# Gated transformer layer with two windowed attention branches, in token blocks

A Trainium2 kernel in raw Bass, and a series of changes to it. Each change is traced through the code, then its result is given.

The kernel takes 4096 tokens in eight blocks of 512; every engine walks the same list `PLAN`, first for block 0, then in a `Fori`, then for block 7. SP loads weights and activations and swaps rotary rows by DMA, ACT makes the high halves of split operands and copies PSUM out, Pool makes the low weight halves and applies the rotary factors, DVE normalises and shapes scores, and PE runs all products and transposes. Semaphores that count over blocks order the engines. SBUF regions serve in turn: `rows` shares `y_hi`, and `xt`, `pre` and `y_lo` share one region. Transposed probabilities pass through `probs_t`, a ring of four slots whose order `check_ring` asserts.

## The inputs

The reference program's inputs, by name, type and shape:

~~~text
x: float32 [1, 4096, 1024]
norm_g: float32 [1, 1024]
w_in: float32 [1, 1024, 5376]
a_sinks: float32 [1, 8]
b_rel_bias: float32 [1, 8, 257]
w_br_a: float32 [1, 512, 1024]
w_br_b: float32 [1, 512, 1024]
gate_bias: float32 [1, 2, 1024]
w_out: float32 [1, 1024, 1024]
final_g: float32 [1024]
~~~

## The kernel

This version passes the check below. Parts that the changes do not touch are left out, as marked.

~~~python
import concourse.bass as bass
from concourse import mybir
import numpy as np
FP32 = mybir.dt.float32
FP32R = mybir.dt.float32r
BF16 = mybir.dt.bfloat16
ALU = mybir.AluOpType
ACT = mybir.ActivationFunctionType
AX = mybir.AxisListType
P = 128
D = 1024
KT = D // P
SEQ = 4096
BLK = 512
TT = BLK // P
NBLK = SEQ // BLK
HD = 64
HALF_ROT = HD // 8
PAIRS = 4
SETS = 2 * PAIRS
CHUNK = 64
A_KEYS = 2 * P
B_KEYS = 5 * P
B_HALF = B_KEYS // 2
BACK = B_KEYS // P - 1
NEG = -1e30
EPS = 1e-5
SCALE = HD ** -0.5
ORDER = [0, 4, 1, 5, 2, 6, 3, 7]
POS = {s: n for n, s in enumerate(ORDER)}
A_TURNS = [[(0, 0), (1, 0)], [(0, 1), (1, 1)], [(0, 2), (1, 2)], [(0, 3), (1, 3), (0, -1), (1, -1)]]
B_TURNS = [[(0, -1)], [(1, -1)], [(0, 0)], [(1, 0)], [(0, -2)], [(1, -2)], [(0, 1)], [(1, 1)],
           [(0, -3), (1, -3)], [(0, 2), (1, 2)], [(0, -4), (1, -4), (0, 3), (1, 3)]]
A_BURSTS = [[0], [1], [2], [3, -1]]
B_BURSTS = [[-1], [0], [-2], [1], [-3], [2], [-4, 3]]
A_OUT = (0, 1, 1, 0)
B_OUT = (0, 1, 0, 1, 0, 0, 1, 0, 0, 1, 0)
RING = 4
def turns_of(s):
    return A_TURNS if s < PAIRS else B_TURNS
def bursts_of(s):
    return A_BURSTS if s < PAIRS else B_BURSTS
def queries_of(s, j):
    back = 1 if s < PAIRS else BACK
    t0, t1 = max(j, 0), min(TT - 1, j + back)
    return t0, t1 - t0 + 1
def segments(s, u, first):
    out, col = [], 0
    for hh, j in turns_of(s)[u]:
        if first and j < 0:
            continue
        t0, n = queries_of(s, j)
        out.append((hh, j, t0, n, col))
        col += n * P
    assert col <= BLK
    return out
def weight_tiles():
    names = "k0 q0 v0 k4 q4 z0 q1 z4 k5 q5 z1 q2 z5 k6 q6 z2 q3 z6 k7 q7 z3 z7"
    tiles = [("vt", kk) for kk in range(O_TILES)] + [(t[0], int(t[1])) for t in names.split()]
    for d in range(AHEAD):
        tiles += [("ga", d), ("gb", d)]
    for d in range(KT):
        tiles.append(("br", d))
        if d + AHEAD < KT:
            tiles += [("ga", d + AHEAD), ("gb", d + AHEAD)]
    return tiles + [("o", e) for e in range(KT)]
AHEAD = 3
HALVES = 2
O_TILES = KT // HALVES
V_BANK = 1
SQUARED_AT = (4, 5, 8, 10)
SPREAD_AT = 12
BROADCAST_AT = 17
NORMED_AT = 18
TILES = weight_tiles()
NW = len(TILES)
assert NW % 2 == 0 and len(set(TILES)) == NW
O_BANKED = 2
A_BEATS = "T0 F G T1 V0 F H D T2 V1 S0 F E0 T3 V2 F S1 V3 F E1 F F S2 F E2 F F S3 F E3 F"
B_BEATS = "F T0 F G T1 F H D T2 V0 F T3 F T4 V1 S0 F T5 E0 F T6 V2 S1 F T7 E1 F T8 V3 S2 F T9 E2 V4 S3 T10 F E3 V5 F V6"
BEATS_QUARTERS = 12
NORM_AFTER = 4
EARLY = 1
ROW_PARTS = 4
SPLIT_AT = (3, 1)
KEPT = range(PAIRS - 1, SETS)
QUARTERS = 4
def block_plan():
    plan = []
    def tile(name, n):
        i = TILES.index((name, n))
        return [[("mm", i, c)] for c in range(QUARTERS - 1)] + [[("mm", i, QUARTERS - 1), ("job", name, n)]]
    def tiles(first, last):
        return [g for t in TILES[TILES.index(first):TILES.index(last) + 1] for g in tile(*t)]
    q, v, k4 = tile("q", 0), tile("v", 0), tile("k", 4)
    lead = [[("mm", n, c)] for n in range(O_TILES) for c in range(QUARTERS)]
    lead[0] = [("claim_v",), *lead[0]]
    lead[-1] = [*lead[-1], ("v_out",)]
    lead += [*tile("k", 0), q[0], [*q[1], ("rope_in_k", 0)], q[2], [("rope_k", 0), *q[3]],
             v[0], [*v[1], ("rope_in", 0)], v[2], [("rope", 0), *v[3]], [("turn_v", 0), *k4[0]], *k4[1:], *tile("q", 4)]
    for t in range(TT):
        at_ = QUARTERS * O_TILES + 15 + t
        lead[at_] = [("scores", 0, t), *lead[at_], ("exps", 0, t)]
        lead[2 * t + 1] = [*lead[2 * t + 1], ("square", t)]
        lead[2 * t + 7] = [*lead[2 * t + 7], ("finish", t)]
        lead[2 * t + 11] = [*lead[2 * t + 11], ("store", t)]
    for steps in lead:
        plan += steps
    fill = tiles(("z", 0), ("gb", AHEAD - 1))
    first_fill = TILES.index(("z", 0))
    for i in range(first_fill, TILES.index(("gb", AHEAD - 1)) + 1):
        name, s = TILES[i]
        at_ = QUARTERS * (i - first_fill + 1)
        if name == "q" and s < PAIRS:
# ... lines 115 to 200 left out
PLAN = block_plan()
def check_plan():
    assert [step[1] for step in PLAN if step[:1] == ("mm",) and step[2] == 0] == list(range(NW))
USES_ACC = ("job", "turn_v", "norm")
check_plan()
def numbered(steps, kinds):
    return {step: n for n, step in enumerate(s for s in steps if s[0] in kinds)}
BRANCH = (("job", "ya"), ("job", "yb"))
JOB = numbered([s for s in PLAN if s[:2] not in BRANCH], USES_ACC)
NJOB = len(JOB)
# ... lines 211 to 233 left out
WHERE, ON_BANK = accumulators()
ROPE_NO = numbered(PLAN, ("rope_k", "rope"))
NROPE = PAIRS + 1
KEEP_NO = numbered(PLAN, ("keep_k", "keep_v"))
NKEEP = len(KEEP_NO)
NUNIT = 2 * SETS * TT
NTILE = SETS * TT
def turn_table(first):
    no, on = {}, [0, 0]
    for step in PLAN:
        if step[0] == "turn_p" and segments(step[1], step[2], first):
            engine = (A_OUT if step[1] < PAIRS else B_OUT)[step[2]]
            on[engine] += 1
            no[step[1:]] = (len(no), engine, on[engine])
    assert len(no) % RING == 0
    return no, on
FIRST_TURN, FIRST_ON = turn_table(True)
TURN, TURN_ON = turn_table(False)
def turns_for(s, v, first):
    table = FIRST_TURN if first else TURN
    return [(s, u) for u in range(len(turns_of(s)))
            if (s, u) in table and any(j in bursts_of(s)[v] for _, j, *_ in segments(s, u, first))]
def check_ring():
    for first, table in ((True, FIRST_TURN), (False, TURN)):
        done, at_ = {}, {}
        for i, step in enumerate(PLAN):
            if step[0] == "values":
                for turn in turns_for(step[1], step[2], first):
                    done[turn] = i
            elif step[0] == "turn_p":
                at_[step[1:]] = i
        order = list(table)
        for k, turn in enumerate(order):
            assert k < RING or done[order[k - RING]] < at_[turn], (first, turn)
check_ring()
def program(nc, x, x_t, w, near, far, sinks, norm_g, final_g, gate_b, rope_tab, eye, out):
    off = [(nc.sbuf_base + 63) // 64 * 64]
    def at(name, shape, dt, offset):
        return nc.alloc_sbuf_tensor_at(name, shape, dt, offset=offset)
    def sb(name, shape, dt=FP32):
        size = int(np.prod(shape[1:])) * (2 if dt == BF16 else 4)
        here = off[0]
        off[0] += (size + 63) // 64 * 64
        return at(name, shape, dt, here)
# ... lines 278 to 294 left out
    y_lo = sb("y_lo", [P, SETS, BLK], FP32R)
    rows = at("rows", [P, TT, D], FP32, y_at)
    xt = at("xt", [P, KT, BLK], FP32, y_at + 4 * KT * BLK)
    m_at = off[0]
    m_hi = sb("m_hi", [P, KT, BLK], FP32R)
    m_lo = sb("m_lo", [P, KT, BLK], FP32R)
    probs_b = [at(f"probs_b{i}", [P, TT, B_KEYS], FP32, m_at + 4 * TT * B_KEYS * i) for i in range(2)]
    pt_at = m_at + 8 * TT * B_KEYS
    probs_t = [at(f"probs_t{i}", [P, BLK], FP32, pt_at + 4 * BLK * i) for i in range(RING)]
    pa_at = pt_at + 4 * BLK * RING
    assert pa_at + 4 * TT * A_KEYS <= off[0]
    y_lo_at = y_at + 4 * SETS * BLK
    pre = at("pre", [P, BLK], FP32, y_lo_at + 4 * BLK * 3)
    bias = sb("bias", [P, 9, A_KEYS])
    x_in0_at = off[0]
    x_in = [sb("x_in0", [P, D]), at("x_in1", [P, D], FP32, q_at)]
    probs_a = [at("probs_a0", [P, TT, A_KEYS], FP32, pa_at), at("probs_a1", [P, TT, A_KEYS], FP32, x_in0_at)]
    g_in = sb("g_in", [P, KT])
    g_out = sb("g_out", [P, D])
    cs = sb("cs", [P, 2, BLK])
    th = sb("th", [P, 2 * AHEAD, BLK])
    gate = sb("gate", [P, BLK])
    part_at = off[0]
    part = sb("part", [P, BLK])
    turned = at("turned", [P, BLK], FP32, part_at)
    whole_at = off[0]
    whole = sb("whole", [P, BLK])
    spread = at("spread", [P, TT, P], FP32, whole_at)
    ident = sb("ident", [P, P])
    rot = sb("rot", [P, BLK])
    far_sb = sb("far_sb", [P, 8])
    sink_sb = sb("sink_sb", [P, 8])
    gb_raw = sb("gb_raw", [P, 2 * KT])
    gb_half = sb("gb_half", [P, 2 * KT])
    sums = sb("sums", [P, 2, 2 * TT])
    negm = sb("negm", [P, 2, 2 * TT])
    mx = sb("mx", [P, 2])
    esink = sb("esink", [P, 2 * TT])
    den = sb("den", [P, 2 * TT])
    rden = sb("rden", [P, 2 * TT])
    ssq = sb("ssq", [P, 2, TT])
    var = sb("var", [P, 2, TT])
# ... lines 337 to 339 left out
    acc = [nc.alloc_psum_tensor(f"acc{i}", [P, BLK], FP32) for i in range(2)]
    sc = [nc.alloc_psum_tensor(f"sc{i}", [P, 2, BLK], FP32) for i in range(2)]
    ps_pt = nc.alloc_psum_tensor("ps_pt", [P, BLK], FP32)
    ps_o = nc.alloc_psum_tensor("ps_o", [P, BLK], FP32)
# ... lines 344 to 367 left out
    v_used = sem("v_used")
    v_out = [sem("v_out_act"), sem("v_out_dve")]
    o_full = sem("o_full")
    rows_added = sem("rows_added")
    scores_full = sem("scores_full")
    scores_shaped = sem("scores_shaped")
    max_ready = sem("max_ready")
    neg_ready = sem("neg_ready")
    probs_ready = sem("probs_ready")
    pt_full = sem("pt_full")
    pt_out = [sem("pt_out_act"), sem("pt_out_dve")]
    pair_valued = sem("pair_valued")
    rope_swapped = sem("rope_swapped")
    rope_cos = sem("rope_cos")
    rope_sin = sem("rope_sin")
    rope_done = sem("rope_done")
    cs_in = sem("cs_in")
    z_tanh = sem("z_tanh")
    sink_exp = sem("sink_exp")
    den_ready = sem("den_ready")
    rden_ready = sem("rden_ready")
    rows_ready = sem("rows_ready")
    y_whole = sem("y_whole")
    y_hi_done = sem("y_hi_done")
    y_done = sem("y_done")
    m_whole = sem("m_whole")
    m_hi_done = sem("m_hi_done")
    m_done = sem("m_done")
# ... lines 396 to 411 left out
    N_CONSTS = 5
    ADDED = HALVES * TT - O_BANKED
    def x_tile(b, t):
        return rows[:, t, :] if isinstance(b, int) and b == 0 else x_in[t % 2][:, :]
    def xt_part(i):
        return slice(i * (KT // 2), (i + 1) * (KT // 2))
    def half_tile(half):
        return slice(half * (KT // 2) * P, (half + 1) * (KT // 2) * P)
    def split_at(step):
        half = SPLIT_AT.index(step[2])
        return step[1] + 2 - half, half
    def wait_full(eng, b, step):
        eng.wait_ge(acc_full, b * NJOB + (JOB[step] + 1))
    def wait_freed(eng, b, step):
        bank_, k = WHERE[step]
        eng.wait_ge(acc_free[bank_], b * ON_BANK[bank_] + (k + 1))
    def bank(step):
        return acc[WHERE[step][0]]
    def free(step):
        return acc_free[WHERE[step][0]]
    def tile_no(b, s, t):
        return b * NTILE + (POS[s] * TT + t)
    def unit(b, s, t, hh):
        return b * NUNIT + (POS[s] * 2 * TT + 2 * t + hh)
    def score_tile(s, hh, t):
        if s < PAIRS:
            return sc[hh][:, t % 2, 0:A_KEYS]
        return sc[hh][:, :, 0:B_HALF]
    def weights_of(s, hh, t):
        return (probs_a if s < PAIRS else probs_b)[hh][:, t, :]
    def head_no(s, hh):
        return s + PAIRS * hh if s < PAIRS else 2 * (s - PAIRS) + hh
    def a_begin(first, t):
        return P if first and t == 0 else CHUNK
    def wait_tile_loaded(eng, b, n):
        eng.wait_ge(w_in[n % 2], 16 * (b * (NW // 2) + (n // 2 + 1)))
    def early_half(n):
        name, idx = TILES[n]
        return name != "br" and not (name == "o" and idx % O_TILES == O_TILES - 1)
    NEARLY = sum(early_half(n) for n in range(NW))
    def wait_tile_used(eng, b, n, half):
# ... lines 453 to 455 left out
        if name == "br":
            eng.wait_ge(y_full, b * (2 * KT) + (2 * idx + half + 1))
        elif half == 0 and early_half(n):
            eng.wait_ge(w_half_used, b * NEARLY + (sum(early_half(i) for i in range(n)) + 1))
        elif name == "vt":
            eng.wait_ge(v_used, b * O_TILES + (idx + 1))
        elif name == "o":
            part_, kk = divmod(idx, O_TILES)
            if kk == O_TILES - 1:
                eng.wait_ge(o_full, b * (HALVES * TT) + TT * (part_ + 1))
            else:
                eng.wait_ge(o_used, b * (KT - HALVES) + (part_ * (O_TILES - 1) + kk + 1))
        else:
            wait_full(eng, b, ("job", name, idx))
    def wait_rows(eng, b):
        eng.wait_ge(rows_added, (b + 1) * ADDED)
        for t in range(O_BANKED):
            wait_freed(eng, b, ("claim_o", t))
    def turned_by(b, turn):
        if isinstance(b, int) and b == 0:
            return FIRST_TURN[turn][0] + 1
        return b * len(TURN) + (TURN[turn][0] + 1 + len(FIRST_TURN) - len(TURN))
    def turn_wait(eng, b, turn):
        if isinstance(b, int) and b == 0:
            _, engine, n = FIRST_TURN[turn]
            eng.wait_ge(pt_out[engine], n)
        else:
            _, engine, n = TURN[turn]
            eng.wait_ge(pt_out[engine], b * TURN_ON[engine] + (n + FIRST_ON[engine] - TURN_ON[engine]))
    def ring(first, turn):
        return probs_t[(FIRST_TURN if first else TURN)[turn][0] % RING]
    def wait_kept(eng, b, kind, s):
        eng.wait_ge(kept, (b - 1) * NKEEP + (KEEP_NO[(kind, s)] + 1))
    def blocks(eng, body):
        body(0, True, False)
        with eng.Fori(1, NBLK - 1) as b:
            body(b, False, False)
        body(NBLK - 1, False, True)
    blk = nc.Block()
    with blk as block:
        @block.sync
        def _(sp):
            def load_w(b, n):
                if n >= NW:
                    b, n = b + 1, n - NW
                g = b * NW + n
                if not (isinstance(b, int) and g < 2):
                    sp.wait_ge(w_split, 2 * g - 2)
                sp.dma_start(w_raw[n % 2][:, :], w[n]).then_inc(w_in[n % 2], 16)
            def load_x(b, t):
                sp.dma_start(x_in[t % 2][:, :], x[bass.ds(b * BLK + t * P, P), :]).then_inc(x_came[t % 2], 16)
            def load_xt(b, i):
                sp.dma_start(xt[:, xt_part(i), :],
                             x_t[bass.ds(b, 1), :, xt_part(i), :].rearrange("a p k t -> (a p) k t")).then_inc(xt_in[i], 16)
            def load_rows(b, part_):
                c = slice(part_ * (D // ROW_PARTS), (part_ + 1) * (D // ROW_PARTS))
                sp.dma_start(rows[:, :, c],
                             x[bass.ds(b * BLK, BLK), c].rearrange("(t p) d -> p t d", p=P)).then_inc(rows_in[part_], 16)
            def swap(b, step):
                wait_freed(sp, b, step)
                for h0 in (0, HD):
                    for to, src in ((h0, h0 + HALF_ROT), (h0 + HALF_ROT, h0)):
                        sp.dma_start(rot[to:to + HALF_ROT, :], pre[src:src + HALF_ROT, :]).then_inc(rope_swapped, 16)
            def store(b, t):
                sp.wait_ge(o_done, b * TT + (t + 1))
                sp.dma_start(out[bass.ds(b * BLK + t * P, P), :], rows[:, t, :]).then_inc(out_sent, 16)
            for t in range(TT):
                sp.dma_start(rows[:, t, :], x[t * P:(t + 1) * P, :]).then_inc(first_x_in[t], 16)
            sp.dma_start(g_in[:, :], norm_g).then_inc(norm_in, 16)
            sp.dma_start(ident[:, :], eye).then_inc(ident_in, 16)
            load_w(0, 0)
            for i in range(2):
                sp.dma_start(xt[:, xt_part(i), :], x_t[0][:, xt_part(i), :]).then_inc(xt_in[i], 16)
            load_w(0, 1)
            for dst, src in ((g_out[:, :], final_g), (bias[:, 0:8, :], near), (far_sb[:, :], far),
                             (sink_sb[:, :], sinks), (gb_raw[:, :], gate_b)):
                sp.dma_start(dst, src).then_inc(consts_in, 16)
            sp.dma_start(cs[:, :, :], rope_tab[0]).then_inc(cs_in, 16)
            sp.wait_ge(zeroed, 6)
            def body(b, first, last):
                for step in PLAN:
                    if step[0] == "mm" and step[2] == 0 and not (last and step[1] + 2 >= NW):
                        load_w(b, step[1] + 2)
                    elif step[0] == "job" and step[1] in ("k", "q") and step[2] < PAIRS:
                        swap(b, step)
                    elif step == ("scores", ORDER[-1], 0) and not last:
                        sp.wait_ge(rope_done, (b + 1) * NROPE)
                        sp.dma_start(cs[:, :, :], rope_tab[bass.ds(b + 1, 1)].rearrange("a p c t -> (a p) c t")).then_inc(cs_in, 16)
                    elif step[0] == "fetch_x" and not last:
                        t = step[1]
                        if t == 0:
                            sp.wait_ge(y_full, b * (2 * KT) + 2 * KT)
                        elif t >= 2:
                            sp.wait_ge(x_ssq, (b + 1) * TT + (t - 1))
                        load_x(b + 1, t)
                    elif step[0] == "fetch_xt" and not last:
                        load_xt(b + 1, step[1])
                    elif step[0] == "fetch_rows":
                        if step[1] == 0:
                            sp.wait_ge(y_full, b * (2 * KT) + 2 * KT)
                        load_rows(b, step[1])
                    elif step[0] == "store" and not first:
                        store(b - 1, step[1])
            blocks(sp, body)
            for t in range(TT):
                store(NBLK - 1, t)
            sp.wait_ge(out_sent, 16 * TT * NBLK)
        @block.gpsimd
        def _(pool):
            def hold(semaphore, count):
                pool.wait_ge(semaphore, count)
                pool.sem_inc(pool_waited, 1)
            pool.memset(mhalf[:, :], -0.5).then_inc(zeroed, 1)
            pool.memset(k_a[:, 0:P], 0.0).then_inc(zeroed, 1)
            pool.memset(v_a[:, 0, :], 0.0).then_inc(zeroed, 1)
            pool.memset(k_b[:, :, 0:BLK], 0.0).then_inc(zeroed, 1)
            pool.memset(v_b[:, 0:TT, :], 0.0).then_inc(zeroed, 1)
            pool.memset(rot[:, :], 0.0).then_inc(zeroed, 1)
            pool.wait_ge(zeroed, 6)
            def rsqrt(which, t, n, got, got_count, mid, done, count):
                hold(got, got_count)
                pool.tensor_scalar(var[:, which, t:t + n], ssq[:, which, t:t + n], 1.0 / D, EPS,
                                   ALU.mult, ALU.add).then_inc(mid, 1)
                hold(mid, count)
                pool.tensor_tensor(rstd[:, which, t:t + n], var[:, which, t:t + n], mhalf[:, 0:n],
                                   ALU.pow).then_inc(done, 1)
            def rsqrt_x(b):
                rsqrt(0, 0, TT, x_ssq, (b + 1) * TT, x_var, x_rstd, b + 1)
            def rsqrt_row(b, t):
                rsqrt(1, t, 1, o_ssq, b * TT + (t + 1), o_var, o_rstd, b * TT + (t + 1))
            def split_lo(b, n, half):
                if n >= NW:
                    b, n = b + 1, n - NW
                c = half_tile(half)
                pool.wait_ge(w_hi_done, b * (2 * NW) + (2 * n + half + 1))
                pool.tensor_tensor(w_lo[n % 2][:, c], w_raw[n % 2][:, c], w_hi[n % 2][:, c].bitcast(FP32),
                                   ALU.subtract).then_inc(w_split, 1)
            def roped(step):
                return k_a[:, P:P + BLK] if step[0].endswith("_k") else q[POS[step[1]] % 2][:, :]
            rsqrt_x(0)
            for half in range(3):
                split_lo(0, half // 2, half % 2)
            def body(b, first, last):
                for step in PLAN:
                    if step[0] == "mm" and step[2] in SPLIT_AT:
                        n, half = split_at(step)
                        if not (last and n >= NW):
                            split_lo(b, n, half)
                    elif step[0] == "keep_k" and not last:
                        s = step[1]
                        hold(scores_full, tile_no(b, s, TT - 1) + 1)
                        if s < PAIRS:
                            pool.tensor_copy(k_a[:, 0:P], k_a[:, BLK:BLK + P]).then_inc(kept, 1)
                        else:
                            pool.tensor_copy(k_b[:, s - PAIRS, 0:BLK], k_b[:, s - PAIRS, BLK:2 * BLK]).then_inc(kept, 1)
                    elif step[0] == "keep_v" and not last:
                        s = step[1]
                        hold(pair_valued, b * SETS + (POS[s] + 1))
                        if s < PAIRS:
                            pool.tensor_copy(v_a[:, 0, :], v_a[:, TT, :]).then_inc(kept, 1)
                        else:
                            c = (s - PAIRS) * P
                            pool.tensor_copy(v_b[:, 0:TT, c:c + P], v_b[:, TT:2 * TT, c:c + P]).then_inc(kept, 1)
                    elif step[0] in ("rope_in", "rope_in_k"):
                        job_ = ("job", "k" if step[0] == "rope_in_k" else "q", step[1])
                        bank_, k = WHERE[job_]
                        hold(acc_free[bank_], b * ON_BANK[bank_] + (k + 1))
                        if step[0] == "rope_in_k" and not first:
                            hold(kept, (b - 1) * NKEEP + (KEEP_NO[("keep_k", PAIRS - 1)] + 1))
                        pool.wait_ge(cs_in, 16 * (b + 1))
                        pool.tensor_tensor(roped(step), pre[:, :], cs[:, 0, :], ALU.mult).then_inc(rope_cos, 1)
                    elif step[0] in ("rope", "rope_k"):
                        no = ROPE_NO[step]
                        hold(rope_cos, b * NROPE + (no + 1))
                        pool.wait_ge(rope_swapped, b * (64 * NROPE) + 64 * (no + 1))
                        pool.tensor_tensor(rot[:, :], rot[:, :], cs[:, 1, :], ALU.mult).then_inc(rope_sin, 1)
                        pool.wait_ge(rope_sin, b * NROPE + (no + 1))
                        pool.tensor_tensor(roped(step), roped(step), rot[:, :], ALU.add).then_inc(rope_done, 1)
                    elif step[0] == "next_rstd" and not last:
                        rsqrt_x(b + 1)
                    elif step[0] == "finish" and not first:
                        rsqrt_row(b - 1, step[1])
            blocks(pool, body)
            for t in range(TT):
                rsqrt_row(NBLK - 1, t)
        @block.tensor
        def _(pe):
            pe.wait_ge(ident_in, 16)
            def claim(b, step):
                bank_, k = WHERE[step]
                if not (isinstance(b, int) and b == 0 and k == 0):
                    pe.wait_ge(acc_free[bank_], b * ON_BANK[bank_] + k)
            def wait_both(b, *jobs):
                early, late = sorted(jobs, key=lambda j: WHERE[j][1])
                wait_freed(pe, b, late)
                if WHERE[early][0] != WHERE[late][0]:
                    wait_freed(pe, b, early)
            def claim_with(b, step, source):
                claim(b, step)
                if WHERE[source][0] != WHERE[step][0]:
                    wait_freed(pe, b, source)
            def turn_rstd(b):
                pe.wait_ge(x_spread, b + 1)
                if not (isinstance(b, int) and b == 0):
                    pe.wait_ge(rows_added, (b - 1) * ADDED + 1)
                for t in range(TT):
                    mm = pe.transpose(ps_rstd[:, t * P:(t + 1) * P], spread[:, t, :], ident[:, :])
                mm.then_inc(rstd_turned, 1)
            turn_rstd(0)
            pe.wait_ge(zeroed, 6)
            def token_products(b, n, c):
                half, kk = divmod(TILES[n][1], O_TILES)
# ... lines 668 to 694 left out
            def value_columns(b, first, n, c):
                kk = TILES[n][1]
                if c % 2 == 0:
                    pe.wait_ge(w_split, b * (2 * NW) + (2 * n + c // 2 + 1))
                    pe.wait_ge(h_done, b * KT + (2 * kk + c // 2 + 1))
                if n == 0 and c == 0 and not first:
                    pe.wait_ge(rows_added, (b - 1) * ADDED + TT)
# ... lines 702 to 715 left out
            def products(b, first, n, c):
# ... lines 717 to 724 left out
                if branch and c % 2 == 0 and not (first and idx == 0):
                    pe.wait_ge((ya_read, yb_read)[c // 2], b * KT + idx)
                elif c == 0 and not branch:
                    claim(b, ("job", name, idx))
# ... lines 729 to 744 left out
                elif c == 1:
                    mm.then_inc(w_half_used, 1)
            def scores(b, first, s, t):
                n = POS[s]
                a_branch = s < PAIRS
# ... lines 750 to 759 left out
                if t == 0:
                    if a_branch:
                        pe.wait_ge(rope_done, b * NROPE + (s + 2))
                        if not first:
                            wait_kept(pe, b, "keep_k", PAIRS - 1)
                    else:
                        wait_both(b, ("job", "k", s), ("job", "q", s))
                        if not first:
                            wait_kept(pe, b, "keep_k", s)
# ... lines 769 to 802 left out
            def values(b, first, s, v):
# ... lines 804 to 807 left out
                if js[0] == every[0]:
                    if s < PAIRS:
                        wait_freed(pe, b, ("turn_v", 0))
                    else:
                        for engine in range(2):
                            pe.wait_ge(v_out[engine], (2 - engine) * b + (2 - engine))
                    if not first:
                        wait_kept(pe, b, "keep_v", max(s, PAIRS - 1))
                    if not (first and POS[s] == 0):
                        pe.wait_ge(y_whole, b * SETS + POS[s])
# ... lines 818 to 831 left out
                if js[-1] == every[-1]:
                    mm.then_inc(pair_valued, 1)
            def turn_four(b, step, src):
                for c in range(4):
                    mm = pe.transpose(bank(step)[:, c * P:(c + 1) * P], src[:, c * P:(c + 1) * P], ident[:, :])
                mm.then_inc(acc_full, 1)
            def body(b, first, last):
                for step in PLAN:
                    kind = step[0]
# ... lines 841 to 861 left out
        def _(act):
            def split_hi(b, n, half):
                if n >= NW:
                    b, n = b + 1, n - NW
                c = half_tile(half)
                wait_tile_loaded(act, b, n)
                if not (isinstance(b, int) and b == 0 and n < 2):
                    wait_tile_used(act, b, n - 2, half)
                act.activation(w_hi[n % 2][:, c], w_raw[n % 2][:, c], ACT.Copy).then_inc(w_hi_done, 1)
            def square_x(b, t):
                if isinstance(b, int) and b == 0:
                    act.wait_ge(first_x_in[t], 16)
                else:
                    act.wait_ge(x_came[t % 2], 16 * ((b - 1) * (TT // 2) + (t // 2 + 1)))
                if t:
                    act.wait_ge(x_ssq, b * TT + t)
                act.activation(junk[:, :], x_tile(b, t), ACT.Square,
                               accum_out=ssq[:, 0, t:t + 1]).then_inc(x_ssq, 1)
            def square_row(b, t):
                if t == 0:
                    wait_rows(act, b)
                else:
                    act.wait_ge(o_ssq, b * TT + t)
                act.activation(junk[:, :], rows[:, t, :], ACT.Square,
                               accum_out=ssq[:, 1, t:t + 1]).then_inc(o_ssq, 1)
            def h_part(b, k):
                act.wait_ge(x_normed, b * KT + (k + 1))
                act.activation(h_hi[:, k, :], xt[:, k, :], ACT.Copy).then_inc(h_hi_done, 1)
            for t in range(TT):
                square_x(0, t)
            for half in range(2):
                split_hi(0, 0, half)
            for k in range(KT):
                h_part(0, k)
            split_hi(0, 1, 0)
            def job_done(b, first, step):
                name, idx = step[1:]
                ps = bank(step)[:, :]
                wait_full(act, b, step)
                if name in ("k", "q") and idx < PAIRS:
                    no = ROPE_NO[("rope_k" if name == "k" else "rope", idx)]
                    if not (first and no == 0):
                        act.wait_ge(rope_done, b * NROPE + no)
                    act.activation(pre[:, :], ps, ACT.Copy,
                                   scale=SCALE if name == "q" else 1.0).then_inc(free(step), 1)
                elif name == "k":
                    if not first:
                        wait_kept(act, b, "keep_k", idx)
                    act.activation(k_b[:, idx - PAIRS, BLK:2 * BLK], ps, ACT.Copy).then_inc(free(step), 1)
                elif name == "q":
                    act.activation(q[POS[idx] % 2][:, :], ps, ACT.Copy, scale=SCALE).then_inc(free(step), 1)
                elif name == "v":
                    act.activation(turned[:, :], ps, ACT.Copy).then_inc(free(step), 1)
                elif name == "z":
                    act.activation(th[:, 0, :], ps, ACT.Tanh, scale=0.5).then_inc(z_tanh, 1)
                elif name in ("ga", "gb"):
                    i = ("ga", "gb").index(name)
                    if name == "ga" and idx == 0:
                        wait_freed(act, b, ("job", "z", ORDER[-1]))
                    act.activation(th[:, 2 * (idx % AHEAD) + i, :], ps, ACT.Tanh, scale=0.5,
                                   bias=gb_half[:, i * KT + idx:i * KT + idx + 1]).then_inc(free(step), 1)
            def body(b, first, last):
                for step in PLAN:
                    kind = step[0]
# ... lines 926 to 929 left out
                    elif kind == "v_out":
                        act.wait_ge(v_used, (b + 1) * O_TILES)
                        if not first:
                            wait_kept(act, b, "keep_v", SETS - 1)
                        for t in (0, 2):
                            act.activation(v_b[:, TT + t, :], ps_v[t], ACT.Copy).then_inc(v_out[0], 1)
                    elif kind == "merge_hi":
                        d = step[1]
                        act.wait_ge(m_whole, b * KT + (d + 1))
                        act.activation(m_hi[:, d, :], whole[:, :], ACT.Copy, scale=0.5).then_inc(m_hi_done, 1)
                    elif kind == "job" and step[1] not in ("ya", "yb"):
                        job_done(b, first, step)
# ... lines 942 to 951 left out
                    elif kind == "turn_p":
                        turn, parts = step[1:], segments(*step[1:], first)
                        if parts and TURN[turn][1] == 0:
                            n = sum(part_[3] for part_ in parts) * P
                            act.wait_ge(pt_full, turned_by(b, turn))
                            act.activation(ring(first, turn)[:, 0:n], ps_pt[:, 0:n], ACT.Copy).then_inc(pt_out[0], 1)
                    elif kind == "sink" and step[1] < PAIRS:
                        s = step[1]
# ... lines 960 to 965 left out
                    elif kind == "gate":
                        s = step[1]
                        act.wait_ge(y_whole, b * SETS + (POS[s] + 1))
                        if s == ORDER[0] and not first:
                            act.wait_ge(out_sent, b * (16 * TT))
                        act.activation(y_hi[:, s, :], whole[:, :], ACT.Copy).then_inc(y_hi_done, 1)
                    elif kind == "next_square" and not last:
                        square_x(b + 1, step[1])
# ... lines 974 to 981 left out
        def _(dve):
            def spread_rstd(b):
                dve.wait_ge(x_rstd, b + 1)
                if not (isinstance(b, int) and b == 0):
                    dve.wait_ge(m_done, b * KT)
                dve.tensor_scalar(spread[:, :, :], rstd[:, 0, :].unsqueeze(2).to_broadcast([P, TT, P]), 1.0, None,
                                  ALU.mult).then_inc(x_spread, 1)
            def norm_x(b, k):
                if k == 0:
                    dve.wait_ge(rstd_turned, b + 1)
                if k % (KT // 2) == 0:
                    dve.wait_ge(xt_in[k // (KT // 2)], 16 * (b + 1))
                dve.scalar_tensor_tensor(out=xt[:, k, :], in0=xt[:, k, :], scalar=g_in[:, k:k + 1],
                                         in1=ps_rstd[:, :], op0=ALU.mult, op1=ALU.mult).then_inc(x_normed, 1)
            def h_rest(b, k):
                dve.wait_ge(h_hi_done, b * KT + (k + 1))
                dve.tensor_tensor(h_lo[:, k, :], xt[:, k, :], h_hi[:, k, :].bitcast(FP32),
                                  ALU.subtract).then_inc(h_done, 1)
            def next_h(b, k):
                norm_x(b, k)
                if k:
                    h_rest(b, k - 1)
                if k == KT - 1:
                    h_rest(b, k)
            def finish(b, t):
                dve.wait_ge(o_rstd, b * TT + (t + 1))
                dve.scalar_tensor_tensor(out=rows[:, t, :], in0=rows[:, t, :], scalar=rstd[:, 1, t:t + 1],
                                         in1=g_out[:, :], op0=ALU.mult, op1=ALU.mult).then_inc(o_done, 1)
            spread_rstd(0)
            dve.wait_ge(norm_in, 16)
            for k in range(KT):
                next_h(0, k)
            dve.wait_ge(consts_in, 16 * N_CONSTS)
            dve.tensor_scalar(gb_half[:, :], gb_raw[:, :], 0.5, None, ALU.mult).then_inc(c_dve, 1)
            for h in range(8):
                dve.tensor_scalar(bias[:, h, :], bias[:, h, :], far_sb[:, h:h + 1], None,
# ... lines 1018 to 1023 left out
            def shape_scores(b, first, s, t, hh):
# ... lines 1025 to 1031 left out
                else:
# ... lines 1033 to 1041 left out
                    tab, dst = bias[:, head_no(s, hh), c:A_KEYS], s_[:, 1, near0 + c:B_HALF]
                dve.tensor_tensor(dst, dst, tab, ALU.add).then_inc(scores_shaped, 1)
            def row_max(b, s, t, hh):
                n, c = POS[s], 2 * t + hh
                nm = negm[:, n % 2, c:c + 1]
                dve.wait_ge(scores_shaped, unit(b, s, t, hh) + 1)
                if s >= PAIRS:
                    dve.tensor_reduce(nm, score_tile(s, hh, t), AX.XY, ALU.max, negate=True).then_inc(neg_ready, 1)
                    return
                head = head_no(s, hh)
                dve.tensor_reduce(mx[:, hh:hh + 1], score_tile(s, hh, t)[:, CHUNK:A_KEYS], AX.X, ALU.max).then_inc(max_ready, 1)
                dve.wait_ge(max_ready, b * (NUNIT // 2) + (n // 2 * 2 * TT + c + 1))
                dve.tensor_scalar(nm, mx[:, hh:hh + 1], sink_sb[:, head:head + 1], -1.0,
                                  ALU.max, ALU.mult).then_inc(neg_ready, 1)
            def job_done(b, first, step):
                name, idx = step[1:]
                if name == "z":
                    n = POS[idx]
                    dve.wait_ge(z_tanh, b * SETS + (n + 1))
                    if n >= 2:
                        wait_freed(dve, b, ("norm", ORDER[n - 2]))
                    elif n == 1 and not first:
                        dve.wait_ge(o_ssq, b * TT)
                    dve.scalar_tensor_tensor(out=z[n % 2][:, :], in0=th[:, 0, :], scalar=1.0,
                                             in1=bank(step)[:, :],
                                             op0=ALU.add, op1=ALU.mult).then_inc(free(step), 1)
                elif name in ("ya", "yb"):
                    i = ("ya", "yb").index(name)
                    wait_freed(dve, b, ("job", ("ga", "gb")[i], idx))
                    dve.wait_ge(y_full, b * (2 * KT) + (2 * idx + i + 1))
                    dst = (part, gate)[i]
                    dve.scalar_tensor_tensor(out=dst[:, :], in0=th[:, 2 * (idx % AHEAD) + i, :], scalar=1.0,
                                             in1=ps_y[i],
                                             op0=ALU.add, op1=ALU.mult).then_inc((ya_read, yb_read)[i], 1)
                    if i:
                        dve.wait_ge(ya_read, b * KT + (idx + 1))
                        dve.wait_ge(yb_read, b * KT + (idx + 1))
                        dve.tensor_tensor(whole[:, :], part[:, :], gate[:, :], ALU.add).then_inc(m_whole, 1)
            def body(b, first, last):
                for step in PLAN:
                    kind = step[0]
# ... lines 1083 to 1100 left out
                    elif kind == "v_out":
                        dve.wait_ge(v_used, (b + 1) * O_TILES)
                        if not first:
                            wait_kept(dve, b, "keep_v", SETS - 1)
# ... lines 1105 to 1175 left out
def kernel(x, norm_g, w_in, a_sinks, b_rel_bias, w_br_a, w_br_b, gate_bias, w_out, final_g):
# ... lines 1177 to 1183 left out
    def columns(name, n):
        if name in ("ga", "gb"):
            return starts[name] + n * P + np.arange(P)
        if n >= PAIRS:
            return starts[name + "b"] + (n - PAIRS) * P + np.arange(P)
        if name in ("k", "v"):
            return starts[name + "a"] + np.arange(P)
        return starts[name + "a"] + a_ch[n * P:(n + 1) * P]
# ... lines 1192 to 1223 left out
    args = {n: nc.dram_tensor(n, a.shape, mybir.dt.from_np(a.dtype), kind="ExternalInput").ap()
            for n, a in arrays.items()}
    args["out"] = nc.dram_tensor("out", (SEQ, D), FP32, kind="ExternalOutput").ap()
# ... lines 1227 to 1230 left out
~~~

## The check

Each version is built for the chip and then run in the instruction-level simulator with its race detector on. The run must end, and the outputs must be finite and agree with the reference within bounds. A version can fail by a data race (a PSUM bank conflict among them), a semaphore race, a deadlock, NaN or inf, wrong values, a read of memory that it has not written, or a refusal by the build. The simulator fills memory that was never written with NaN and refuses most reads of bytes that still belong to an earlier tile.

## Change 1, to the kernel above

~~~diff
--- before.py
+++ after.py
@@ -304,7 +304,7 @@
     pa_at = pt_at + 4 * BLK * RING
     assert pa_at + 4 * TT * A_KEYS <= off[0]
     y_lo_at = y_at + 4 * SETS * BLK
-    pre = at("pre", [P, BLK], FP32, y_lo_at + 4 * BLK * 3)
+    pre = [at(f"pre{i}", [P, BLK], FP32, y_lo_at + 4 * BLK * n) for i, n in enumerate((3, 6))]
     bias = sb("bias", [P, 9, A_KEYS])
     x_in0_at = off[0]
     x_in = [sb("x_in0", [P, D]), at("x_in1", [P, D], FP32, q_at)]
@@ -321,7 +321,7 @@
     whole = sb("whole", [P, BLK])
     spread = at("spread", [P, TT, P], FP32, whole_at)
     ident = sb("ident", [P, P])
-    rot = sb("rot", [P, BLK])
+    rot = [sb("rot0", [P, BLK]), at("rot1", [P, BLK], FP32, y_lo_at + 4 * BLK * 7)]
     far_sb = sb("far_sb", [P, 8])
     sink_sb = sb("sink_sb", [P, 8])
     gb_raw = sb("gb_raw", [P, 2 * KT])
@@ -377,9 +377,10 @@
     pt_full = sem("pt_full")
     pt_out = [sem("pt_out_act"), sem("pt_out_dve")]
     pair_valued = sem("pair_valued")
-    rope_swapped = sem("rope_swapped")
+    rope_swapped = [sem(f"rope_swapped{i}") for i in range(2)]
     rope_cos = sem("rope_cos")
     rope_sin = sem("rope_sin")
+    rot_zeroed = sem("rot_zeroed")
     rope_done = sem("rope_done")
     cs_in = sem("cs_in")
     z_tanh = sem("z_tanh")
@@ -512,10 +513,11 @@
                 sp.dma_start(rows[:, :, c],
                              x[bass.ds(b * BLK, BLK), c].rearrange("(t p) d -> p t d", p=P)).then_inc(rows_in[part_], 16)
             def swap(b, step):
+                i = ROPE_NO[("rope_k" if step[1] == "k" else "rope", step[2])] % 2
                 wait_freed(sp, b, step)
                 for h0 in (0, HD):
                     for to, src in ((h0, h0 + HALF_ROT), (h0 + HALF_ROT, h0)):
-                        sp.dma_start(rot[to:to + HALF_ROT, :], pre[src:src + HALF_ROT, :]).then_inc(rope_swapped, 16)
+                        sp.dma_start(rot[i][to:to + HALF_ROT, :], pre[i][src:src + HALF_ROT, :]).then_inc(rope_swapped[i], 16)
             def store(b, t):
                 sp.wait_ge(o_done, b * TT + (t + 1))
                 sp.dma_start(out[bass.ds(b * BLK + t * P, P), :], rows[:, t, :]).then_inc(out_sent, 16)
@@ -570,7 +572,7 @@
             pool.memset(v_a[:, 0, :], 0.0).then_inc(zeroed, 1)
             pool.memset(k_b[:, :, 0:BLK], 0.0).then_inc(zeroed, 1)
             pool.memset(v_b[:, 0:TT, :], 0.0).then_inc(zeroed, 1)
-            pool.memset(rot[:, :], 0.0).then_inc(zeroed, 1)
+            pool.memset(rot[0][:, :], 0.0).then_inc(zeroed, 1)
             pool.wait_ge(zeroed, 6)
             def rsqrt(which, t, n, got, got_count, mid, done, count):
                 hold(got, got_count)
@@ -601,6 +603,9 @@
                         n, half = split_at(step)
                         if not (last and n >= NW):
                             split_lo(b, n, half)
+                    if step == ("mm", TILES.index(("k", 0)), 0):
+                        hold(h_done, (b + 1) * KT)
+                        pool.memset(rot[1][:, :], 0.0).then_inc(rot_zeroed, 1)
                     elif step[0] == "keep_k" and not last:
                         s = step[1]
                         hold(scores_full, tile_no(b, s, TT - 1) + 1)
@@ -623,14 +628,15 @@
                         if step[0] == "rope_in_k" and not first:
                             hold(kept, (b - 1) * NKEEP + (KEEP_NO[("keep_k", PAIRS - 1)] + 1))
                         pool.wait_ge(cs_in, 16 * (b + 1))
-                        pool.tensor_tensor(roped(step), pre[:, :], cs[:, 0, :], ALU.mult).then_inc(rope_cos, 1)
+                        no = ROPE_NO[(step[0].replace("_in", ""), step[1])]
+                        pool.tensor_tensor(roped(step), pre[no % 2][:, :], cs[:, 0, :], ALU.mult).then_inc(rope_cos, 1)
                     elif step[0] in ("rope", "rope_k"):
                         no = ROPE_NO[step]
                         hold(rope_cos, b * NROPE + (no + 1))
-                        pool.wait_ge(rope_swapped, b * (64 * NROPE) + 64 * (no + 1))
-                        pool.tensor_tensor(rot[:, :], rot[:, :], cs[:, 1, :], ALU.mult).then_inc(rope_sin, 1)
+                        pool.wait_ge(rope_swapped[no % 2], b * (64 * (3 - no % 2)) + 64 * (no // 2 + 1))
+                        pool.tensor_tensor(rot[no % 2][:, :], rot[no % 2][:, :], cs[:, 1, :], ALU.mult).then_inc(rope_sin, 1)
                         pool.wait_ge(rope_sin, b * NROPE + (no + 1))
-                        pool.tensor_tensor(roped(step), roped(step), rot[:, :], ALU.add).then_inc(rope_done, 1)
+                        pool.tensor_tensor(roped(step), roped(step), rot[no % 2][:, :], ALU.add).then_inc(rope_done, 1)
                     elif step[0] == "next_rstd" and not last:
                         rsqrt_x(b + 1)
                     elif step[0] == "finish" and not first:
@@ -900,9 +906,11 @@
                 wait_full(act, b, step)
                 if name in ("k", "q") and idx < PAIRS:
                     no = ROPE_NO[("rope_k" if name == "k" else "rope", idx)]
-                    if not (first and no == 0):
-                        act.wait_ge(rope_done, b * NROPE + no)
-                    act.activation(pre[:, :], ps, ACT.Copy,
+                    if not first or no >= 2:
+                        act.wait_ge(rope_done, b * NROPE + max(no - 1, 0))
+                    if no == 1:
+                        act.wait_ge(rot_zeroed, b + 1)
+                    act.activation(pre[no % 2][:, :], ps, ACT.Copy,
                                    scale=SCALE if name == "q" else 1.0).then_inc(free(step), 1)
                 elif name == "k":
                     if not first:
~~~

This change doubles `pre` and `rot`, placing the second copies in the `y_lo` region, zeroes `rot[1]` every block under `rot_zeroed`, and gives each parity its own `rope_swapped`. Two things are to be checked: whether `pre[1]` and `rot[1]` are written only while no other tensor's live data occupies those bytes, and whether each wait on `rope_swapped[no % 2]` counts exactly the swaps of its parity.

`xt` starts at `y_at + 4 * KT * BLK` and `y_lo` at `y_at + 4 * SETS * BLK`. `KT` and `SETS` are both 8, so `pre[1]` lies on `xt[:, 6, :]` and `rot[1]` on `xt[:, 7, :]`. The last reader of each slice is `h_rest`, which raises `h_done` once per slice and waits for ACT's read through `h_hi_done`. The memset follows `hold(h_done, (b + 1) * KT)`, so all eight slices are dead. ACT's first write of `pre[1]`, rope 1, waits for `rot_zeroed` at `b + 1`. Rope 3 is the last user; `scores` of set 2 waits for `rope_done` at `b * NROPE + 4`, and sets 6 and 7, which own these `y_lo` slots, stand behind set 2 in `ORDER`.

A swap is four DMAs of 16, so 64. Ropes 0, 2, 4 add 192 per block and ropes 1, 3 add 128, which is `64 * (3 - no % 2)`. Within a block the waits ask 64, 128, 192 and 64, 128. From rope 2 on, ACT frees the bank only after `rope_done` counts rope `no - 2`; ropes 0 and 1 wait for the whole earlier block. No later swap fills an earlier count.

Verdict: it passes the check.

Result: the version passed the check.

## Change 2, on top of change 1

~~~diff
--- before.py
+++ after.py
@@ -76,8 +76,8 @@
 NW = len(TILES)
 assert NW % 2 == 0 and len(set(TILES)) == NW
 O_BANKED = 2
-A_BEATS = "T0 F G T1 V0 F H D T2 V1 S0 F E0 T3 V2 F S1 V3 F E1 F F S2 F E2 F F S3 F E3 F"
-B_BEATS = "F T0 F G T1 F H D T2 V0 F T3 F T4 V1 S0 F T5 E0 F T6 V2 S1 F T7 E1 F T8 V3 S2 F T9 E2 V4 S3 T10 F E3 V5 F V6"
+A_BEATS = "T0 F G T1 F H D T2 V0 V1 S0 F E0 T3 F F S1 V2 V3 F E1 F S2 F E2 F F S3 F E3 F"
+B_BEATS = "F T0 F G T1 F H D T2 F T3 F V0 V1 S0 T4 F T5 E0 F T6 V2 S1 F T7 E1 F T8 V3 S2 F T9 E2 V4 S3 T10 F E3 F V5 V6"
 BEATS_QUARTERS = 12
 NORM_AFTER = 4
 EARLY = 1
@@ -96,10 +96,10 @@
     lead = [[("mm", n, c)] for n in range(O_TILES) for c in range(QUARTERS)]
     lead[0] = [("claim_v",), *lead[0]]
     lead[-1] = [*lead[-1], ("v_out",)]
-    lead += [*tile("k", 0), q[0], [*q[1], ("rope_in_k", 0)], q[2], [("rope_k", 0), *q[3]],
-             v[0], [*v[1], ("rope_in", 0)], v[2], [("rope", 0), *v[3]], [("turn_v", 0), *k4[0]], *k4[1:], *tile("q", 4)]
+    lead += [*tile("k", 0), [*q[0], ("rope_in_k", 0)], q[1], [("rope_k", 0), *q[2]], q[3],
+             [*v[0], ("rope_in", 0)], v[1], [("rope", 0), *v[2]], v[3], [("turn_v", 0), *k4[0]], *k4[1:], *tile("q", 4)]
     for t in range(TT):
-        at_ = QUARTERS * O_TILES + 15 + t
+        at_ = QUARTERS * O_TILES + 16 + t
         lead[at_] = [("scores", 0, t), *lead[at_], ("exps", 0, t)]
         lead[2 * t + 1] = [*lead[2 * t + 1], ("square", t)]
         lead[2 * t + 7] = [*lead[2 * t + 7], ("finish", t)]
@@ -906,8 +906,8 @@
                 wait_full(act, b, step)
                 if name in ("k", "q") and idx < PAIRS:
                     no = ROPE_NO[("rope_k" if name == "k" else "rope", idx)]
-                    if not first or no >= 2:
-                        act.wait_ge(rope_done, b * NROPE + max(no - 1, 0))
+                    if not (first and no < 2):
+                        act.wait_ge(rope_done, b * NROPE + no - 1)
                     if no == 1:
                         act.wait_ge(rot_zeroed, b + 1)
                     act.activation(pre[no % 2][:, :], ps, ACT.Copy,
~~~

This change moves the first ropes one quarter earlier and the first scores one later, reorders `A_BEATS` and `B_BEATS`, and makes the wait before writing `pre` `b * NROPE + no - 1`. Two things are to be checked: whether every reader of `pre[0]` in one block has finished before the next block's first write, and whether each `probs_t` slot is consumed by `values` before `turn_p` refills it.

Rope 4, for `q3`, is the last user of `pre[0]` in a block. Pool raises `rope_done` for it only after `rope_cos` and `rope_swapped[0]` have counted both readers. Rope 0 of the next block now asks for four of those five ropes, but it also stands behind `wait_full` for `k0`. PE raises that count after `scores` of set 3 in the earlier block, which waited for `rope_done` at `b * NROPE + (s + 2)`, all five. The readers are therefore finished.

Turn k reuses the slot of turn k - 4. In `B_BEATS`, `V0` and `V1` use turns 0 to 3 before `T4`; `V2` uses 4 and 5 before `T8`; `V3` uses 6 and 7 before `T10`; `V4`, `V5` and `V6` use 8, 9 and 10 before the next set. `A_BEATS` ends its four turns with `V3`. In block 0 the B turns are 2, 3, 6, 7, 9, 10, and `V1` precedes `T9`. The Trainium skill's page "TensorE: Matmul & The Clock Gate" says matmuls complete in program order, so a refill's `pt_full` follows those reads.

Verdict: it passes the check.

Result: the version passed the check.

## Change 3, on top of change 1

~~~diff
--- before.py
+++ after.py
@@ -96,10 +96,10 @@
     lead = [[("mm", n, c)] for n in range(O_TILES) for c in range(QUARTERS)]
     lead[0] = [("claim_v",), *lead[0]]
     lead[-1] = [*lead[-1], ("v_out",)]
-    lead += [*tile("k", 0), q[0], [*q[1], ("rope_in_k", 0)], q[2], [("rope_k", 0), *q[3]],
-             v[0], [*v[1], ("rope_in", 0)], v[2], [("rope", 0), *v[3]], [("turn_v", 0), *k4[0]], *k4[1:], *tile("q", 4)]
+    lead += [*tile("k", 0), [*q[0], ("rope_in_k", 0)], q[1], [("rope_k", 0), *q[2]], q[3],
+             [*v[0], ("rope_in", 0)], v[1], [("rope", 0), *v[2]], v[3], [("turn_v", 0), *k4[0]], *k4[1:], *tile("q", 4)]
     for t in range(TT):
-        at_ = QUARTERS * O_TILES + 15 + t
+        at_ = QUARTERS * O_TILES + 16 + t
         lead[at_] = [("scores", 0, t), *lead[at_], ("exps", 0, t)]
         lead[2 * t + 1] = [*lead[2 * t + 1], ("square", t)]
         lead[2 * t + 7] = [*lead[2 * t + 7], ("finish", t)]
@@ -377,7 +377,7 @@
     pt_full = sem("pt_full")
     pt_out = [sem("pt_out_act"), sem("pt_out_dve")]
     pair_valued = sem("pair_valued")
-    rope_swapped = [sem(f"rope_swapped{i}") for i in range(2)]
+    rope_swapped = sem("rope_swapped")
     rope_cos = sem("rope_cos")
     rope_sin = sem("rope_sin")
     rot_zeroed = sem("rot_zeroed")
@@ -514,10 +514,12 @@
                              x[bass.ds(b * BLK, BLK), c].rearrange("(t p) d -> p t d", p=P)).then_inc(rows_in[part_], 16)
             def swap(b, step):
                 i = ROPE_NO[("rope_k" if step[1] == "k" else "rope", step[2])] % 2
+                if i:
+                    sp.wait_ge(rot_zeroed, b + 1)
                 wait_freed(sp, b, step)
                 for h0 in (0, HD):
                     for to, src in ((h0, h0 + HALF_ROT), (h0 + HALF_ROT, h0)):
-                        sp.dma_start(rot[i][to:to + HALF_ROT, :], pre[i][src:src + HALF_ROT, :]).then_inc(rope_swapped[i], 16)
+                        sp.dma_start(rot[i][to:to + HALF_ROT, :], pre[i][src:src + HALF_ROT, :]).then_inc(rope_swapped, 16)
             def store(b, t):
                 sp.wait_ge(o_done, b * TT + (t + 1))
                 sp.dma_start(out[bass.ds(b * BLK + t * P, P), :], rows[:, t, :]).then_inc(out_sent, 16)
@@ -633,7 +635,7 @@
                     elif step[0] in ("rope", "rope_k"):
                         no = ROPE_NO[step]
                         hold(rope_cos, b * NROPE + (no + 1))
-                        pool.wait_ge(rope_swapped[no % 2], b * (64 * (3 - no % 2)) + 64 * (no // 2 + 1))
+                        pool.wait_ge(rope_swapped, b * (64 * NROPE) + 64 * (no + 1))
                         pool.tensor_tensor(rot[no % 2][:, :], rot[no % 2][:, :], cs[:, 1, :], ALU.mult).then_inc(rope_sin, 1)
                         pool.wait_ge(rope_sin, b * NROPE + (no + 1))
                         pool.tensor_tensor(roped(step), roped(step), rot[no % 2][:, :], ALU.add).then_inc(rope_done, 1)
~~~

This change shifts the lead's rope and score steps by one quarter, counts all swaps on a single `rope_swapped`, and makes `swap` wait on `rot_zeroed` for odd ropes. Two things are to be checked: whether SP's wait on `rot_zeroed` can always be met without a cycle, and whether `rope_swapped` reaching `64 * (no + 1)` within a block proves that swap `no` has landed.

Pool raises `rot_zeroed` at the first product of `k0`, after `hold(h_done, (b + 1) * KT)` and before any rope of the block. ACT already waits for `rot_zeroed` at `b + 1` before it frees `q0`, and SP's `wait_freed` needs that release. The new wait therefore asks for nothing SP did not already depend on, and rope 3 finds it met. There is no cycle.

Pool's rope 0 in block 0 waits for `rope_swapped` at 64, the four DMAs of swap 0. For `q0`, rope 1, ACT skips the `rope_done` wait in the first block, writes `pre[1]` and frees the bank, so SP issues swap 1 while Pool may still be waiting. Three DMAs of swap 0 and one of swap 1 also make 64.

The Trainium skill's page "DMA: Bandwidth & Descriptors" has rules by which an 8-partition HWDGE transfer uses 8 engines and the sequencer adds the other 8 at once. Swap 1's four DMAs can thus put 32 on the count before any of its data lands. Pool can then multiply `rot[0]` before swap 0 has landed, a semaphore race.

Verdict: it fails with a semaphore race.

Result: the version failed with a semaphore race.

~~~text
SemaphoreRace: SP (I-150) increments semaphore 138:rope_swapped from 64 to 80 and is not ordered after Pool (I-1144)'s wait for it >= 64, which can be met by SP (I-142) (incremented it to 16), SP (I-143) (incremented it to 32), SP (I-144) (incremented it to 48), SP (I-145) (incremented it to 64) and also by SP (I-143) (incremented it to 32), SP (I-144) (incremented it to 48), SP (I-145) (incremented it to 64) and this update: on hardware the wait may pass after either.
~~~

## Change 4, on top of change 2

~~~diff
--- before.py
+++ after.py
@@ -76,8 +76,8 @@
 NW = len(TILES)
 assert NW % 2 == 0 and len(set(TILES)) == NW
 O_BANKED = 2
-A_BEATS = "T0 F G T1 F H D T2 V0 V1 S0 F E0 T3 F F S1 V2 V3 F E1 F S2 F E2 F F S3 F E3 F"
-B_BEATS = "F T0 F G T1 F H D T2 F T3 F V0 V1 S0 T4 F T5 E0 F T6 V2 S1 F T7 E1 F T8 V3 S2 F T9 E2 V4 S3 T10 F E3 F V5 V6"
+A_BEATS = "T0 F G T1 V0 F H D T2 V1 S0 F E0 T3 V2 F S1 V3 F E1 F F S2 F E2 F F S3 F E3 F"
+B_BEATS = "F T0 F G T1 F H D T2 V0 F T3 F T4 V1 S0 F T5 E0 F T6 V2 S1 F T7 E1 F T8 V3 S2 F T9 E2 V4 S3 T10 F E3 V5 F V6"
 BEATS_QUARTERS = 12
 NORM_AFTER = 4
 EARLY = 1
@@ -377,7 +377,7 @@
     pt_full = sem("pt_full")
     pt_out = [sem("pt_out_act"), sem("pt_out_dve")]
     pair_valued = sem("pair_valued")
-    rope_swapped = [sem(f"rope_swapped{i}") for i in range(2)]
+    rope_swapped = sem("rope_swapped")
     rope_cos = sem("rope_cos")
     rope_sin = sem("rope_sin")
     rot_zeroed = sem("rot_zeroed")
@@ -517,7 +517,7 @@
                 wait_freed(sp, b, step)
                 for h0 in (0, HD):
                     for to, src in ((h0, h0 + HALF_ROT), (h0 + HALF_ROT, h0)):
-                        sp.dma_start(rot[i][to:to + HALF_ROT, :], pre[i][src:src + HALF_ROT, :]).then_inc(rope_swapped[i], 16)
+                        sp.dma_start(rot[i][to:to + HALF_ROT, :], pre[i][src:src + HALF_ROT, :]).then_inc(rope_swapped, 16)
             def store(b, t):
                 sp.wait_ge(o_done, b * TT + (t + 1))
                 sp.dma_start(out[bass.ds(b * BLK + t * P, P), :], rows[:, t, :]).then_inc(out_sent, 16)
@@ -633,7 +633,7 @@
                     elif step[0] in ("rope", "rope_k"):
                         no = ROPE_NO[step]
                         hold(rope_cos, b * NROPE + (no + 1))
-                        pool.wait_ge(rope_swapped[no % 2], b * (64 * (3 - no % 2)) + 64 * (no // 2 + 1))
+                        pool.wait_ge(rope_swapped, b * (64 * NROPE) + 64 * (no + 1))
                         pool.tensor_tensor(rot[no % 2][:, :], rot[no % 2][:, :], cs[:, 1, :], ALU.mult).then_inc(rope_sin, 1)
                         pool.wait_ge(rope_sin, b * NROPE + (no + 1))
                         pool.tensor_tensor(roped(step), roped(step), rot[no % 2][:, :], ALU.add).then_inc(rope_done, 1)
~~~

This change restores the earlier `A_BEATS` and `B_BEATS` and counts the swaps of both `rot` buffers on a single `rope_swapped`. Two things are to be checked: whether each wait on `rope_swapped` can pass only after all four DMAs of that rope's own swap have landed, and whether the restored beats consume each `probs_t` slot before `turn_p` refills it.

`rope_swapped` now takes 16 from each of four DMAs for every rope, whichever `rot` the rope uses. Pool's rope 0 in block 0 waits for 64. Swap 1 writes `rot[1]` from `pre[1]`, and SP issues it as soon as `q0` is freed. ACT frees `q0` after waiting for `acc_full` and `rot_zeroed`; `if not (first and no < 2)` skips `rope_done` there, and `rot_zeroed` is raised by Pool before rope 0. Nothing on that path follows Pool's wait for 64.

Swap 0 and swap 1 can therefore be in flight together. Issue order on SP does not make them land in order, so 48 from swap 0 and 16 from swap 1 meet the wait while one DMA into `rot[0]` is outstanding. The count does not tell the two swaps apart, which is a semaphore race.

The beats hold. In `B_BEATS`, `V0` precedes `T4`, `V1` precedes `T6`, `V2` precedes `T8` and `V3` precedes `T10`; `V4` to `V6` close the set. `A_BEATS` consumes its four turns in order, so every turn k - 4 is used before turn k.

Verdict: it fails with a semaphore race.

Result: the version failed with a semaphore race.

~~~text
SemaphoreRace: SP (I-149) increments semaphore 138:rope_swapped from 64 to 80 and is not ordered after Pool (I-1138)'s wait for it >= 64, which can be met by SP (I-142) (incremented it to 16), SP (I-143) (incremented it to 32), SP (I-144) (incremented it to 48), SP (I-145) (incremented it to 64) and also by SP (I-143) (incremented it to 32), SP (I-144) (incremented it to 48), SP (I-145) (incremented it to 64) and this update: on hardware the wait may pass after either.
~~~

## Change 5, on top of change 2

~~~diff
--- before.py
+++ after.py
@@ -34,7 +34,7 @@
 A_BURSTS = [[0], [1], [2], [3, -1]]
 B_BURSTS = [[-1], [0], [-2], [1], [-3], [2], [-4, 3]]
 A_OUT = (0, 1, 1, 0)
-B_OUT = (0, 1, 0, 1, 0, 0, 1, 0, 0, 1, 0)
+B_OUT = (1, 0, 0, 1, 0, 0, 1, 1, 0, 0, 0)
 RING = 4
 def turns_of(s):
     return A_TURNS if s < PAIRS else B_TURNS
@@ -77,7 +77,7 @@
 assert NW % 2 == 0 and len(set(TILES)) == NW
 O_BANKED = 2
 A_BEATS = "T0 F G T1 F H D T2 V0 V1 S0 F E0 T3 F F S1 V2 V3 F E1 F S2 F E2 F F S3 F E3 F"
-B_BEATS = "F T0 F G T1 F H D T2 F T3 F V0 V1 S0 T4 F T5 E0 F T6 V2 S1 F T7 E1 F T8 V3 S2 F T9 E2 V4 S3 T10 F E3 F V5 V6"
+B_BEATS = "F T0 F G T1 F H D T2 F T3 F V0 V1 S0 S1 T4 F E0 T5 F E1 T6 F T7 F V2 V3 S2 S3 T8 F E2 T9 F T10 E3 F V4 V5 V6"
 BEATS_QUARTERS = 12
 NORM_AFTER = 4
 EARLY = 1
@@ -513,7 +513,6 @@
                 sp.dma_start(rows[:, :, c],
                              x[bass.ds(b * BLK, BLK), c].rearrange("(t p) d -> p t d", p=P)).then_inc(rows_in[part_], 16)
             def swap(b, step):
-                i = ROPE_NO[("rope_k" if step[1] == "k" else "rope", step[2])] % 2
                 wait_freed(sp, b, step)
                 for h0 in (0, HD):
                     for to, src in ((h0, h0 + HALF_ROT), (h0 + HALF_ROT, h0)):
@@ -538,9 +537,11 @@
                 for step in PLAN:
                     if step[0] == "mm" and step[2] == 0 and not (last and step[1] + 2 >= NW):
                         load_w(b, step[1] + 2)
-                    elif step[0] == "job" and step[1] in ("k", "q") and step[2] < PAIRS:
-                        swap(b, step)
-                    elif step == ("scores", ORDER[-1], 0) and not last:
+                    if step[0] == "mm" and step[2] == 0 and step[1]:
+                        name, idx = TILES[step[1] - 1]
+                        if name in ("k", "q") and idx < PAIRS:
+                            swap(b, ("job", name, idx))
+                    if step == ("scores", ORDER[-1], 0) and not last:
                         sp.wait_ge(rope_done, (b + 1) * NROPE)
                         sp.dma_start(cs[:, :, :], rope_tab[bass.ds(b + 1, 1)].rearrange("a p c t -> (a p) c t")).then_inc(cs_in, 16)
                     elif step[0] == "fetch_x" and not last:
@@ -906,8 +907,8 @@
                 wait_full(act, b, step)
                 if name in ("k", "q") and idx < PAIRS:
                     no = ROPE_NO[("rope_k" if name == "k" else "rope", idx)]
-                    if not (first and no < 2):
-                        act.wait_ge(rope_done, b * NROPE + no - 1)
+                    if not first or no >= 2:
+                        act.wait_ge(rope_done, b * NROPE + max(no - 1, 0))
                     if no == 1:
                         act.wait_ge(rot_zeroed, b + 1)
                     act.activation(pre[no % 2][:, :], ps, ACT.Copy,
~~~

This change revises `B_OUT` and `B_BEATS`, issues each `swap` at the next tile's first product, drops the assignment of `i` inside `swap`, and rewrites the wait before `pre`. Two things are to be checked: whether the new beats free each `probs_t` slot before `turn_p` refills it, and whether `i` in `swap` selects the `rot`, `pre` and `rope_swapped` entries that each rope uses.

In the new `B_BEATS`, `V0` and `V1` use turns 0 to 3 before `T4`, and `V2` and `V3` use turns 4 to 7 before `T8`. `V4`, `V5` and `V6` use 8, 9 and 10 before the next A set. Every turn k - 4 is consumed before turn k, so the ring holds; `B_OUT` only reassigns the copying engine.

`swap` no longer assigns `i`, so the name resolves to the variable of SP's `for i in range(2):`, which ends at 1. Swap 0, for `k0`, then moves `pre[1]` into `rot[1]`, while ACT wrote `pre[0]`. It stands behind `load_w` of tile 7, which waits for `w_split` at 12; Pool makes that twelfth split after the memset. The Trainium skill's page "GPSIMD Engine Reference" has each core take instructions in order, so the destination is ordered.

The source is not. ACT first writes `pre[1]` for `q0`, after all four quarters of `q0`, and beyond that `w_split` wait swap 0 needs only `k0` freed. Slot 6 still belongs to `xt`, so the read is refused. `rope_swapped[0]` never rises either, but only rope 0's later wait would meet that.

Verdict: it reads memory that it has not written, or goes out of bounds.

Result: the version read memory that it had not written, or went out of bounds.

~~~text
RuntimeError: Attempt to read data for sbuf tensor pre1_79 (id: 36) accessed memory that's potentially conflicting with
  - xt_69 (line 272, 
~~~

## Change 6, on top of change 2

~~~diff
--- before.py
+++ after.py
@@ -513,7 +513,6 @@
                 sp.dma_start(rows[:, :, c],
                              x[bass.ds(b * BLK, BLK), c].rearrange("(t p) d -> p t d", p=P)).then_inc(rows_in[part_], 16)
             def swap(b, step):
-                i = ROPE_NO[("rope_k" if step[1] == "k" else "rope", step[2])] % 2
                 wait_freed(sp, b, step)
                 for h0 in (0, HD):
                     for to, src in ((h0, h0 + HALF_ROT), (h0 + HALF_ROT, h0)):
@@ -906,8 +905,8 @@
                 wait_full(act, b, step)
                 if name in ("k", "q") and idx < PAIRS:
                     no = ROPE_NO[("rope_k" if name == "k" else "rope", idx)]
-                    if not (first and no < 2):
-                        act.wait_ge(rope_done, b * NROPE + no - 1)
+                    if not first or no >= 2:
+                        act.wait_ge(rope_done, b * NROPE + max(no - 1, 0))
                     if no == 1:
                         act.wait_ge(rot_zeroed, b + 1)
                     act.activation(pre[no % 2][:, :], ps, ACT.Copy,
~~~

This change drops the assignment of `i` inside `swap` and writes the `rope_done` wait before `pre` with `max(no - 1, 0)`. Two things are to be checked: whether `i` in `swap` selects, for every rope, the same `rot`, `pre` and `rope_swapped` entries that `job_done` and the rope steps use, and whether the `rope_done` wait protects each `pre[no % 2]` from being overwritten before its readers finish.

SP's block runs `for i in range(2):` for the first `xt` loads, which leaves `i` at 1. With its own assignment gone, `swap` takes that 1 for every rope. Swap 0, for `k0`, therefore writes `rot[1]` from `pre[1]`, while ACT wrote `pre[0]` and Pool will read `rot[0]`.

Pool zeroes `rot[1]` at the first product of `k0`, tile 4. Only ACT waits for `rot_zeroed`, and only at `no == 1`, for `q0`. Swap 0 waits for the release of `k0`, which does not pass through it. SP's last `w_split` wait before the swap is `load_w` of tile 6, which asks for 10; Pool's tenth split precedes the memset. Memset and DMA thus write the same rows unordered, a data race. The same DMA reads `pre[1]`, still holding `xt`, and `rope_swapped[0]` never rises; the missing order exists before a byte moves and before rope 0 waits.

The `rope_done` wait is in order: ropes 0 and 1 ask for `b * NROPE`, the whole earlier block, and ropes 2 to 4 count rope `no - 2`, the last user of the same `pre`.

Verdict: it fails with a data race.

Result: the version failed with a data race.

~~~text
RaceCondition: Single-core race (core 0)
WRITE(rot1_96) without proper synchronization with prior op WRITE(rot1_96) which is Pool instruction #25, but this WRITE is only synchronized with Pool instructions through #23. The current op is SDMA packets on HWDGE queue of SP (qSPDynamicHW) engines 0,1,2,3,4,5,6,7 (#21 on engine 0).
Prior Instruction I-1124 :  PL Memset out=[dt.float32@rot1_96_set:[[512, 128], [1, 512]]] mode=Const constant=0  update:S[rot_zeroed]++1
Current Instruction I-142 :  SP DMACopy wait:S[acc_free0]>=1 out=[dt.float32@rot1_96_set:[[512, 8], [1, 512]]] in=[dt.float32@pre1_79_set+4096:[[512, 8], [1, 512]]] queue=qSPDynamicHW mode=Copy oob_is_err=True cce_op=AluOpType.bypass single_packet=False ant_dge_precooked=False  update:S[rope_swapped1]+=16
~~~
